# A change to a kernel

A Trainium2 kernel in raw Bass. Each change is traced through the code before it is run; then its result is given, and at the end why.

## The inputs

From the reference program:

~~~python
D_MODEL = 1024
BATCH = 1
SEQ = 512
DEPTH = 2
N_A = DEPTH // 2
N_B = DEPTH - N_A
N_HEADS = 16
HEAD_DIM = D_MODEL // N_HEADS
CONV_W = 31
FFN_DIM = 2816
FFN_CONV_W = 3
PLE_DIM = 256
Q_BLOCK = 128
LN_EPS = 1e-5
DN_ALPHA = (2.0 * DEPTH) ** 0.25
DN_BETA = (8.0 * DEPTH) ** -0.25
DEPTH_2 = 1
HEAD_DIM_2 = 64
ROPE_DIM = HEAD_DIM_2 // 4
ROPE_THETA = 500000.0
DIFF_HEADS = 4
DIFF_V_DIM = 2 * HEAD_DIM_2
NSA_HEADS = 8
NSA_KV_HEADS = 2
NSA_GROUP = NSA_HEADS // NSA_KV_HEADS
N_BRANCH = 3
CMP_BLOCK = 32
CMP_STRIDE = 16
CMP_HIDDEN = 4 * HEAD_DIM_2
SEL_BLOCK = 64
SEL_TOP_N = 16
WINDOW = 512
D_FF = 2816
SEL_Q_CHUNK = 64
MIX_WIDTH = DIFF_HEADS * DIFF_V_DIM + NSA_HEADS * HEAD_DIM_2
IN_SIZES = (DIFF_HEADS * 2 * HEAD_DIM_2, DIFF_HEADS * 2 * HEAD_DIM_2, DIFF_HEADS * DIFF_V_DIM,
            NSA_HEADS * HEAD_DIM_2) + (NSA_KV_HEADS * HEAD_DIM_2,) * 6 + (NSA_HEADS * N_BRANCH,)
IN_WIDTH = sum(IN_SIZES)
EPS = 1e-6
NEG_INF = -1e30
FORCE_SCORE = 1e9
def setup_inputs(seed=0):
    out = dict(first_inputs(seed))
    for name, value in second_inputs(seed + 1).items():
        if name != "x":
            out[name + "_2"] = value
    return out
def setup_inputs(seed=0):
    import zlib
    import numpy as np
    out = dict(_drawn_inputs(seed))
    spreads = {}
    factors = {'a_pw1_b': 4.302,
     'a_ln_g': 4.801,
     'a_ln_b': 4.452,
     'ffn_conv_b': 6.452,
     'lambda_k2_2': 40.875,
     'cmp_pe_k_2': 25.554,
     'a_pw2_b': 3.458}
    for name, (base, spread) in spreads.items():
        noise = np.random.default_rng([zlib.crc32(name.encode()), seed]).standard_normal(out[name].shape)
        drawn = base * np.exp(spread * noise) if base else spread * noise
        out[name] = jnp.asarray(drawn.astype(out[name].dtype))
    for name, factor in factors.items():
        out[name] = (out[name] * factor).astype(out[name].dtype)
    return out
~~~

## The kernel

This version passes the check below. Parts that the changes do not touch are left out, as marked.

~~~python
from contextlib import ExitStack
import concourse.bass as bass
from concourse import mybir
F32 = mybir.dt.float32
F32R = mybir.dt.float32r
BF16 = mybir.dt.bfloat16
ACT = mybir.ActivationFunctionType
ALU = mybir.AluOpType
AX_X = mybir.AxisListType.X
P = 128
S = 512
D = 1024
KT = D // P
LAST = KT - 1
F = 2816
FT = F // P
# ... lines 17 to 45 left out
SLOTS = 4
TAIL = 2
PAD = 2 * P
LEAD = SLOTS - 1
# ... lines 50 to 63 left out
CHUNK = {}
NCHUNKS = 0
for _n, _k in COUNTS:
    CHUNK[_n] = NCHUNKS
# ... lines 68 to 81 left out
ROWS = ["pw2_b", "mix_g0", "mix_b0", "ffn_g0", "ffn_b0", "mix_g1", "mix_b1", "ffn_g1", "ffn_b1", "ff1_post", "mix_post",
# ... lines 83 to 98 left out
NITEMS = len(ITEMS)
# ... lines 100 to 116 left out
PARTS = [(3,), (2, 0), (1,)]
# ... lines 118 to 122 left out
SEVEN_FROM = (2, 2, 4, 4)
SEVENS = [(FT - n) // 2 for n in SEVEN_FROM]
PAIRED = (1, 1, 2, 2)
QH = KT // 2
MIX_S1, MIX_S2, MIX_S3 = 1, 0, 2
def build_block(nc, ws, xT, xN, pT, params, consts, rope, w1, rows, out):
    with ExitStack() as ctx:
        def sb(name, shape, dt=F32):
            return ctx.enter_context(nc.sbuf_tensor(name, shape, dt))
        def sem(name):
            return ctx.enter_context(nc.semaphore(name))
# ... lines 134 to 136 left out
        raw, = overlay([("raw", [P, SLOTS, 1024], F32)])
        wL = sb("wL", [P, SLOTS, 1024], F32R)
# ... lines 139 to 204 left out
        def pc(name, n=0, w=1):
            return par[:, bass.ds(PCOL[name] + n, w)]
# ... lines 207 to 211 left out
        raw_loaded = [sem(f"raw_loaded{j}") for j in range(SLOTS)]
        high_ready = sem("high_ready")
        low_ready = sem("low_ready")
        chunk_done = sem("chunk_done")
# ... lines 216 to 226 left out
        log_ready = sem("log_ready")
        rstd_ready = sem("rstd_ready")
        normed = sem("normed")
# ... lines 230 to 236 stand in the diff
        pre_sum = sem("pre_sum")
        stat_step = sem("stat_step")
        post_std = sem("post_std")
# ... lines 240 to 269 left out
        h_made = sem("h_made")
        h_high = sem("h_high")
        h_ready = sem("h_ready")
# ... lines 273 to 278 stand in the diff
        product_done = sem("product_done")
        first_kept = sem("first_kept")
        seven_sum = sem("seven_sum")
# ... lines 282 to 349 left out
        def rope_parts(i):
            name, h = ITEMS[i][1:]
            ring = cosine[:, ROPES.index(i) % 2, :]
# ... lines 353 to 376 left out
        def seven_at(inst, t):
            return sum(a * b for a, b in zip(SEVENS[:inst], PAIRED)) + t
        def plain_gates(inst):
            return sum(SEVEN_FROM[:inst]) + sum(a for a, b in zip(SEVENS[:inst], PAIRED) if b == 1)
        def seven_lows(inst):
# ... lines 382 to 387 stand in the diff
            if n < 2:
                return tmpR[:, 4 + 2 * n, :], tmpR[:, 5 + 2 * n, :], tmp[:, 5 + 2 * n, :]
            return rowR[:, 0, :], rowR[:, 1, :], b_row[:, S:D]
        def half_bank(b):
            return ps[b][:, 0:S // 2]
        def x_quarter(t, kh, th):
# ... lines 394 to 399 stand in the diff
        @block.sync
        def _(sp_e):
            sp_e.dma_start(raw[:, 0, :], ws[0]).then_inc(raw_loaded[0], 16)
            for k in range(KT):
                sp_e.dma_start(tmp[:, k, :], xT[k * P:k * P + P, :]).then_inc(x_loaded[k], 16)
                if k == FIRST_TILES - 1:
                    sp_e.dma_start(raw[:, 1, :], ws[1]).then_inc(raw_loaded[1], 16)
            sp_e.dma_start(raw[:, 2, :], ws[2]).then_inc(raw_loaded[2], 16)
            sp_e.dma_start(con[:], consts).then_inc(in_loaded, 16)
            sp_e.dma_start(par[:], params).then_inc(in_loaded, 16)
            sp_e.dma_start(raw[:, 3, :], ws[3]).then_inc(raw_loaded[3], 16)
            def load(t, j):
                c = t * SLOTS + j
                sp_e.wait_ge(chunk_done, c - SLOTS + 1)
                sp_e.dma_start(raw[:, j, :], ws[bass.ds(c, 1)].rearrange("o p n -> (o p) n"))\
                    .then_inc(raw_loaded[j], 16)
            def shift(n):
                j = n % 2
                if n >= 2:
                    sp_e.wait_ge(conv_done, n - 1)
                sp_e.wait_ge(glu_banks_free, n + 3)
                for c in range(LANES):
                    g = gpad[GROUP * c:GROUP * c + GROUP, j, 0:WIDE]
                    windows = bass.AP(g.tensor, g.offset, [g.ap[0], (1, LANES), g.ap[1]])
                    sp_e.dma_start(shifted[:, j, c, :], windows).then_inc(g_shifted[j], 16)
            for n in range(KT):
                c = SLOTS + 2 * n
                load(c // SLOTS, c % SLOTS)
                if n < LAST:
# ... lines 429 to 439 stand in the diff
            for half in range(2):
                w = slice(half * S, half * S + S)
                sp_e.wait_ge(block_taken, 8 * FULL["down3"] + 2 * (QT - 1) + half + 1)
                sp_e.dma_start(out[(QT - 1) * P:QT * P, w], xr[:, QT - 1, w]).then_inc(out_done, 16)
            sp_e.wait_ge(out_done, 16 * (QT + 1))
        @block.gpsimd
        def _(pool):
            def split(t, j):
                pool.wait_ge(high_ready, t * SLOTS + (j + 1))
                pool.tensor_tensor(wL[:, j, :], raw[:, j, :], fp(wH[:, j, :]), ALU.subtract).then_inc(low_ready, 1)
            def conv_part(n):
                j = n % 2
                pool.wait_ge(conv_free, n + 1)
                for i in range(1, pool_taps(n)):
# ... lines 454 to 459 left out
                    pool.tensor_tensor(pool_sum[:, j, :], first, prods[:, i, :], ALU.add).then_inc(pool_added, 1)
            def splits(lo, hi):
                up, down = -(-lo // SLOTS) * SLOTS, hi // SLOTS * SLOTS
                for c in range(lo, up):
                    split(c // SLOTS, c % SLOTS)
                with pool.Fori(up // SLOTS, down // SLOTS) as t:
                    for j in range(SLOTS):
                        split(t, j)
                for c in range(down, hi):
                    split(c // SLOTS, c % SLOTS)
            def low_of_last_sum(u, j, t):
# ... lines 471 to 483 stand in the diff
                    for i in (d0, d0 + 1):
                        split(i // SLOTS, i % SLOTS)
                    return d0 + 2
                with pool.Fori(0, SEVENS[inst]) as t:
                    for i in (c + 2, c + 3):
                        pool.wait_ge(high_ready, t * SLOTS + (i + 1))
                        pool.tensor_tensor(wL[:, i % SLOTS, :], raw[:, i % SLOTS, :], fp(wH[:, i % SLOTS, :]), ALU.subtract)\
                            .then_inc(low_ready, 1)
                return CHUNK[f"down{inst}"] + 2
# ... lines 493 to 501 left out
            lo, hi = hybrid0 + LEAD, hybrid0 + LEAD + NITEMS
            begun = 2 * KT + SLOTS
            for inst in range(3):
                splits(begun, CHUNK[f"gateup{inst}"] + 2 * SEVEN_FROM[inst] + (2 if PAIRED[inst] == 1 else 0))
                begun = plain_splits(inst)
            splits(begun, lo)
            for i in ROPES:
                whole, high, low = rope_parts(i)
                pool.wait_ge(rope_high, ROPES.index(i) + 1)
                pool.tensor_tensor(low, whole, fp(high), ALU.subtract).then_inc(rope_low, 1)
            pool.wait_ge(low_ready, hi)
            splits(hi, CHUNK["gateup3"] + 2 * SEVEN_FROM[3])
            splits(plain_splits(3), NCHUNKS)
        @block.tensor
        def _(pe):
# ... lines 517 to 521 left out
            def tile_product(bank, c, slot, rH=xH, rL=xL):
# ... lines 523 to 526 left out
                mm.then_inc(chunk_done, 1)
            def first_pair(b0, b1, c):
                def tile(i, b, k):
# ... lines 530 to 532 left out
                    if k == KT - 1:
                        mm.then_inc(chunk_done, 1)
# ... lines 535 to 567 left out
            def first_chunks(outs, c, name, xname, src, turn_at, fill):
# ... lines 569 to 575 left out
                for h in range(2):
                    for k in range(KT):
# ... lines 578 to 582 left out
                        for i, b in enumerate(outs):
                            mm = three(b[:, HALF[h]], ((c + i) % SLOTS, slice(k * P, k * P + P)), xH[:, k, HALF[h]],
                                       xL[:, k, HALF[h]], k == 0, k == KT - 1)
                            if h == 1 and k == KT - 1:
                                mm.then_inc(chunk_done, 1)
# ... lines 588 to 592 left out
            def full_product(name, nk, rH, rL, ready, banks_free, begun=()):
                c0 = CHUNK[name]
                def one_k(k):
# ... lines 596 to 603 left out
                    mm.then_inc(chunk_done, 1)
                def last_chunks():
                    pe.wait_ge(low_ready, c0 + nk)
                    ready(nk - 1)
                    for q in range(QT):
                        for k in range(nk - TAIL, nk):
# ... lines 610 to 613 left out
                            if q == QT - 1:
                                mm.then_inc(chunk_done, 1)
# ... lines 616 to 683 left out
            def paired_products(inst, t, j):
                u = seven_at(inst, j)
                s0, s1 = ((CHUNK[f"gateup{inst}"] + 2 * SEVEN_FROM[inst] + 2 * j + i) % SLOTS for i in range(2))
# ... lines 687 to 721 left out
            def seven_products(inst, t):
                u = seven_at(inst, 0)
                s0, s1 = ((CHUNK[f"gateup{inst}"] + 2 * SEVEN_FROM[inst] + 2 + i) % SLOTS for i in range(2))
# ... lines 725 to 762 left out
            def ffn(inst, xname):
# ... lines 764 to 781 left out
                cp = c0 + 2 * SEVEN_FROM[inst]
# ... lines 783 to 1151 left out
            for h in range(DIFF_HEADS):
# ... lines 1153 to 1155 left out
                pe.wait_ge(rope_low, ROPES.index(8 + 3 * h) + 1)
# ... lines 1157 to 1165 left out
            for i in range(DIFF_HEADS, MAPS + 1):
                j, branch = (i - DIFF_HEADS) // 2, (i - DIFF_HEADS) % 2
                ends = j and not branch
                if i < MAPS:
                    pe.wait_ge(rope_low, ROPES.index(19 + j) + 1)
# ... lines 1171 to 1195 left out
        def _(act):
            def load_p(layer):
                act.dma_start(pf[:], pT[layer].rearrange("(k p) t -> p k t", p=P)).then_inc(p_loaded, 16)
            def high(c, t=0):
                act.wait_ge(raw_loaded[c % SLOTS], t * 16 + 16 * (c // SLOTS + 1))
                act.activation(wH[:, c % SLOTS, :], raw[:, c % SLOTS, :], ACT.Copy).then_inc(high_ready, 1)
            def high_after(c, t=0):
                act.wait_ge(chunk_done, t * SLOTS + (c + 1))
# ... lines 1204 to 1226 left out
            def conf_norm():
# ... lines 1228 to 1243 left out
                for q in range(QT):
                    t = slice(q * P, q * P + P)
                    for b in range(2):
                        act.wait_ge(c_back, 2 * q + b + 1)
                        for n in range(4 * b, 4 * b + 4):
                            o = n % 4 * P
                            act.activation(tmp[:, n, t], ps[2 * q + b][:, o:o + P], ACT.Silu, scale=pc("aln_g", n),
                                           bias=pc("aln_b", n)).then_inc(affine, 1)
                            if n % 2:
# ... lines 1253 to 1259 stand in the diff
                               bias=cc("eps", 2)[:, eps:eps + 1]).then_inc(stat_step, 1)
                steps[0] += 1
                act.wait_ge(stat_step, steps[0])
                ins = act.activation(figure(name, q, to), figure(name, q, 9), ACT.Exp, scale=-0.5)
# ... lines 1264 to 1268 left out
            def deviation(name, q):
# ... lines 1270 to 1274 left out
                act.sem_inc(post_std, 1)
# ... lines 1276 to 1282 left out
            def post_block(name, q):
                if q < QT - 1:
                    act.wait_ge(block_done, (QT - 1) * FULL[name] + q + 1)
                else:
                    act.wait_ge(chunk_done, CHUNK[name] + dict(COUNTS)[name])
# ... lines 1288 to 1291 left out
                act.sem_inc(post_std, 1)
# ... lines 1293 to 1322 left out
            def mix_norm(layer):
                name, xname = ("pw2", "wo")[layer], f"mix{layer}"
                c0 = CHUNK[f"ple{layer}"]
                def keep(q):
                    if q < QT - 1:
                        act.wait_ge(proj_done, (QT - 1) * layer + q + 1)
                    else:
                        act.wait_ge(chunk_done, c0 + 2)
# ... lines 1331 to 1347 left out
            def ple(layer):
# ... lines 1349 to 1355 left out
                for b in range(8):
                    if b < 7:
                        act.wait_ge(gate_done, 7 * layer + b + 1)
                    else:
                        act.wait_ge(chunk_done, c0 + KT + 2)
# ... lines 1361 to 1370 left out
            def ffn(inst):
# ... lines 1372 to 1374 left out
                cp = c0 + 2 * base
# ... lines 1376 to 1391 left out
                for f in range(base):
                    if PAIRED[inst] == 1 or c0 + 2 * f + LEAD < cp:
                        high_after(c0 + 2 * f)
                    else:
                        act.wait_ge(chunk_done, c0 + 2 * f + 1)
# ... lines 1397 to 1403 left out
                def seven_highs(t):
                    high(cs, t)
                    act.wait_ge(w_mixed, t * 4 + (4 * u + 2))
                    high(cs + 1, t)
                    act.wait_ge(w_mixed, t * 4 + (4 * u + 3))
                    high_mixed(MIX_S2)
                    high_mixed(MIX_S1)
                    if inst < 2:
                        act.wait_ge(w_mixed, t * 4 + (4 * u + 4))
                        high_mixed(MIX_S3)
                    act.wait_ge(chunk_done, t * 4 + (cp + 1))
                    plain_gate(0, t * 2 + base, t, base)
                    if inst >= 2:
                        act.wait_ge(w_mixed, t * 4 + (4 * u + 4))
                        high_mixed(MIX_S3)
                def seven_gates(t, last=False):
                    high(cp + 4, t)
                    act.wait_ge(product_done, t * 5 + (5 * u + 1))
                    act.activation(tmp[:, 3, HALF[0]], half_bank(6), ACT.Copy).then_inc(first_kept, 1)
                    if last:
                        act.wait_ge(product_done, t * 5 + (5 * u + 2))
                        high_h(0)
                    high(cp + 5, t)
                    act.wait_ge(chunk_done, t * 4 + (cs + 1))
# ... lines 1428 to 1431 left out
                    if last:
# ... lines 1433 to 1440 left out
                        act.activation(tmp[:, 1, HALF[1]], tmp[:, 1, HALF[1]], ACT.Silu).then_inc(seven_gate, 1)
                def high_h(f):
# ... lines 1443 to 1455 stand in the diff
                    ba, g, kept = half_bank(seven_banks(j)[0]), tmp[:, j, :], tmp[:, 2 + j, HALF[0]]
                    act.wait_ge(product_done, t * 10 + (5 * (u + j) + 1))
                    act.activation(kept, ba, ACT.Copy).then_inc(first_kept, 1)
                    if last:
                        high(d0)
                        act.wait_ge(product_done, t * 10 + (5 * (u + j) + 2))
# ... lines 1462 to 1465 left out
                    act.wait_ge(chunk_done, t * 4 + (cp + 2 * j + 1))
                    act.activation(g[:, HALF[0]], ba, ACT.Silu).then_inc(seven_gate, 1)
                    if last:
# ... lines 1469 to 1471 left out
                if PAIRED[inst] == 2:
                    paired_highs(0, 0)
                    with act.Fori(0, count - 1) as t:
# ... lines 1475 to 1477 left out
                    paired_gates(count - 1, 1, last=True)
                else:
                    with act.Fori(0, count - 1) as t:
# ... lines 1481 to 1483 left out
                    seven_gates(count - 1, last=True)
                high(d0 + 2)
                act.wait_ge(product_done, 5 * seven_at(inst + 1, 0))
                high_h(4)
                act.wait_ge(chunk_done, d0)
# ... lines 1489 to 1538 left out
            def copy_qkv(p, j, which):
                act.wait_ge(chunk_done, CHUNK["qkv"] + 3 * p + which + 1)
# ... lines 1541 to 1548 left out
                act.sem_inc(q_free, 1)
            def copy_values(p, j):
# ... lines 1551 to 1553 left out
                act.sem_inc(q_free, 1)
# ... lines 1555 to 1585 left out
            act.sem_inc(q_free, 1)
# ... lines 1587 to 1597 left out
            load_row("mix_g1", g_row)
# ... lines 1599 to 1603 left out
            load_row("ffn_g1", g_row)
            load_row("ffn_b1", b_row[:])
# ... lines 1606 to 1616 left out
            pre_block("down1", "ff1_pre", 3)
            high_after(CHUNK["gateup2"] - 1)
            high_tiles("ff1_pre", 1, 0, 4, gain="ff1_pre")
# ... lines 1620 to 1626 stand in the diff
                post_block(name, 0)
                post_block(name, 1)
                pre_block(name, xname, 0)
# ... lines 1630 to 1638 left out
            halve_row("ff1_post")
            ffn(2)
            post_and_pre("down2", "mix_pre", "hybrid")
            act.wait_ge(chunk_done, CHUNK["down2"] + FT)
# ... lines 1643 to 1650 left out
            def copy_turned_item(i):
# ... lines 1652 to 1657 left out
                else:
# ... lines 1659 to 1661 left out
                    if name == "dv":
                        act.wait_ge(item_read[b], FINISHED[i])
                        act.sem_inc(dv_ready, 1)
            def high_part(i):
                whole, high_, low = rope_parts(i)
                act.wait_ge(roped, ROPES.index(i) + 1)
# ... lines 1668 to 1785 left out
        def _(dve):
# ... lines 1787 to 1844 left out
            def shift_block(xname, q):
                dve.wait_ge(x_normed, QT * TURN[xname] + q + 1)
                dve.tensor_tensor(xr[:, q, :], xg[:, q, :], b_row[:], ALU.add).then_inc(res_step, 1)
# ... lines 1848 to 1852 left out
            def update_block(name, q):
# ... lines 1854 to 1858 left out
                for half in range(2):
                    w = slice(half * S, half * S + S)
                    dve.wait_ge(gained, 8 * POST_OF[name] + 2 * q + half + 1)
                    dve.scalar_tensor_tensor(xr[:, q, w], ps[2 * q + half], figure(name, q, 4), xr[:, q, w], ALU.mult,
                                             ALU.add).then_inc(block_taken, 1)
# ... lines 1864 to 1891 left out
            def mix_x(to, a, b, op):
                dve.tensor_tensor(sumX[:, to, :, :], a, b, op).then_inc(x_mixed, 1)
# ... lines 1894 to 1951 left out
            def ffn(inst, xname):
                c0 = CHUNK[f"gateup{inst}"]
                base, count = SEVEN_FROM[inst], SEVENS[inst]
                cp = c0 + 2 * base
                cs = cp + 2
                s0, s1 = cs % SLOTS, (cs + 1) % SLOTS
                u = seven_at(inst, 0)
                dve.sem_inc(h_made, 2)
                def older_taps(to, src, f, t, at):
                    dve.wait_ge(tap2, t * 2 + (FT * inst + at + 1))
                    for tap in (1, 0):
                        back = FCONV_W - 1 - tap
                        dve.scalar_tensor_tensor(to[:, back:S], src[:, 0:S - back], pc(f"fcw{inst}", f * FCONV_W + tap),
                                                 to[:, back:S], ALU.mult, ALU.add).then_inc(tap10, 1)
                        if tap == 1:
                            dve.wait_ge(tap10, t * 4 + (2 * FT * inst + 2 * at + 1))
                def plain_first(f):
# ... lines 1969 to 1971 left out
                    dve.wait_ge(chunk_done, c0 + 2 * f + 2)
                    dve.tensor_tensor(whole_h(f), ps[5 + 2 * (f % 2)][:], tmp[:, f % 2, :], ALU.mult).then_inc(h_made, 1)
                def paired_sums(t, j):
                    c = cp + 2 * j
                    s0, s1 = c % SLOTS, (c + 1) % SLOTS
                    parts = [mixed_parts(j % 2, n) for n in range(3)]
# ... lines 1978 to 2009 stand in the diff
                    low_mixed(MIX_S1, 2)
                if inst >= 2:
# ... lines 2012 to 2025 left out
                def mix_weights(t):
                    for s, c in ((s0, cs), (s1, cs + 1)):
                        dve.wait_ge(raw_loaded[s], t * 16 + 16 * (c // SLOTS + 1))
                    a11, a12 = raw[:, s0, 0:S], raw[:, s0, S:2 * S]
                    a21, a22 = raw[:, s1, 0:S], raw[:, s1, S:2 * S]
                    sums = [sumW[:, n, 1, :] for n in range(3)]
                    dve.tensor_tensor(sums[MIX_S1], a11, a21, ALU.add).then_inc(w_mixed, 1)
                    dve.wait_ge(w_mixed, t * 4 + (4 * u + 1))
                    dve.tensor_tensor(a21, a21, a22, ALU.add).then_inc(w_mixed, 1)
                    dve.wait_ge(w_mixed, t * 4 + (4 * u + 2))
                    dve.tensor_tensor(sums[MIX_S2], a21, a11, ALU.add).then_inc(w_mixed, 1)
                    dve.wait_ge(w_mixed, t * 4 + (4 * u + 3))
                    dve.tensor_tensor(sums[MIX_S3], sums[MIX_S2], a12, ALU.add).then_inc(w_mixed, 1)
                    def low_slot(s, c):
                        dve.wait_ge(high_ready, t * 4 + (c + 1))
                        dve.tensor_tensor(wL[:, s, :], raw[:, s, :], fp(wH[:, s, :]), ALU.subtract).then_inc(seven_low, 1)
                    def low_mixed(n, made):
                        dve.wait_ge(w_mix_high, t * 3 + (3 * u + made))
                        dve.tensor_tensor(mixW[:, n, 1, :], sums[n], fp(mixW[:, n, 0, :]), ALU.subtract).then_inc(seven_low, 1)
                    dve.wait_ge(w_mixed, t * 4 + (4 * u + 4))
# ... lines 2046 to 2052 left out
                def plain_h(t):
                    dve.wait_ge(gate_act, t + (plain_gates(inst) + base + 1))
                    dve.wait_ge(chunk_done, t * 4 + (cp + 2))
                    dve.tensor_tensor(whole_h(t * 2 + base), ps[5][:], tmp[:, 0, :], ALU.mult).then_inc(h_made, 1)
                def seven_h(t, last=False):
# ... lines 2058 to 2062 left out
                    dve.wait_ge(product_done, t * 5 + (5 * u + 2))
                    dve.tensor_tensor(w, half_bank(7), kept, ALU.subtract).then_inc(seven_sum, 1)
                    dve.wait_ge(product_done, t * 5 + (5 * u + 3))
                    dve.wait_ge(seven_sum, t * 5 + (5 * u + 1))
                    dve.tensor_tensor(kept, w, half_bank(4), ALU.subtract).then_inc(seven_sum, 1)
                    dve.wait_ge(product_done, t * 5 + (5 * u + 4))
                    dve.wait_ge(seven_sum, t * 5 + (5 * u + 2))
                    dve.tensor_tensor(h[:, HALF[1]], half_bank(5), kept, ALU.add).then_inc(seven_sum, 1)
                    if last:
                        low_h(0)
                    dve.wait_ge(product_done, t * 5 + (5 * u + 5))
# ... lines 2074 to 2076 left out
                    dve.wait_ge(chunk_done, t * 4 + (cs + 2))
                    dve.tensor_tensor(h[:, HALF[0]], half_bank(5), w, ALU.add).then_inc(seven_sum, 1)
# ... lines 2079 to 2085 left out
                def paired_h(t, j, last=False):
                    h = whole_h(t * 2 + (base + j))
                    v = u + j
# ... lines 2089 to 2095 stand in the diff
                        dve.wait_ge(product_done, t * 10 + (5 * v + n))
# ... lines 2097 to 2109 stand in the diff
                    dve.tensor_tensor(h[:, HALF[1]], be, kept, ALU.add).then_inc(seven_sum, 1)
                    if last:
                        low_h(0)
                    else:
                        low_mixed(MIX_S2, 1)
                        low_slot(1)
                    produced(5)
                    dve.tensor_tensor(g[:, HALF[1]], bc, w, ALU.subtract).then_inc(seven_sum, 1)
                    if not last:
                        low_mixed(MIX_S1, 2)
                    dve.wait_ge(chunk_done, t * 4 + (cp + 2 * j + 2))
                    dve.tensor_tensor(h[:, HALF[0]], be, w, ALU.add).then_inc(seven_sum, 1)
# ... lines 2122 to 2124 left out
                if PAIRED[inst] == 2:
                    with dve.Fori(0, count - 1) as t:
# ... lines 2127 to 2129 left out
                    paired_h(count - 1, 1, last=True)
                else:
                    with dve.Fori(0, count - 1) as t:
# ... lines 2133 to 2137 left out
                    seven_h(count - 1, last=True)
# ... lines 2139 to 2141 left out
            dve.sem_inc(conv_free, 2)
            sums = (ps[6][:], ps[7][:])
            steps = dve_taps(0) + 2
            def finish_conv(n):
                dve.wait_ge(conv_done, n + 1)
                dve.wait_ge(taps, steps * n + dve_taps(n) + 2)
                dve.tensor_tensor(tmp[:, n, :], tmp[:, n, :], ps[4 + n % 2][:], ALU.add).then_inc(conv_free, 1)
                dve.wait_ge(conv_free, n + 3)
                dve.sem_inc(src_ready, 1)
            def gate(n):
                j = n % 2
                dve.wait_ge(glu_sig, n + 1)
                dve.wait_ge(chunk_done, 2 * n + 2)
# ... lines 2155 to 2158 left out
                dve.scalar_tensor_tensor(gpad[:, j, CONV_W - 1:], ps[2 * j + 1][:], pc("pw1_ba", n), sq[j],
                                         ALU.add, ALU.mult).then_inc(glu_banks_free, 1)
            for n in range(KT):
# ... lines 2162 to 2165 left out
                for i in range(dve_taps(n)):
# ... lines 2167 to 2174 left out
                    if i == 0:
                        ins = dve.tensor_scalar(sums[0], g, w, pc("dw_b", n), ALU.mult, ALU.add)
                    elif i == 1:
                        ins = dve.tensor_scalar(sums[1], g, w, None, ALU.mult)
                    else:
                        ins = dve.scalar_tensor_tensor(sums[i % 2], g, w, sums[i % 2], ALU.mult, ALU.add)
# ... lines 2181 to 2185 left out
                dve.tensor_tensor(tmp[:, n, :], sums[0], pool_sum[:, j, :], ALU.add).then_inc(taps, 1)
                dve.wait_ge(taps, steps * n + dve_taps(n) + 1)
                dve.tensor_tensor(tmp[:, n, :], sums[1], tmp[:, n, :], ALU.add).then_inc(taps, 1)
            finish_conv(KT - 1)
# ... lines 2190 to 2210 stand in the diff
                    centre_block("down0", q)
            low_tiles("ffn0", 0, 0, 2, shift="ffn_b0")
            centre_block("down0", 3)
            low_tiles("ffn0", 0, 2, 4, shift="ffn_b0")
            low_tiles("ffn0", 1, 0, 4, shift="ffn_b0")
            for q in range(QT):
                finish_block("down0", q)
            def scan(p, n, h, i, qt, o, w):
                dve.wait_ge(rest_ready, p * 6 + (2 * n + h + 1))
                left = ps[2 * n + h][:, o:o + w][:, ::-1]
                dve.tensor_tensor_scan(left, left, zero[:, 0:1].broadcast_to([P, w]), 1.0, ALU.mult, ALU.add)\
# ... lines 2222 to 2233 left out
            def pair(p, bank, more=True):
# ... lines 2235 to 2244 left out
                m = bass.ds(p, 1)
# ... lines 2246 to 2251 left out
            low_keys(0)
            with dve.Fori(0, KT - 1) as p:
                pair(p, value_bank(0))
# ... lines 2255 to 2271 stand in the diff
            finish_block("down1", 0)
            centre_block("down1", 1)
            finish_block("down1", 1)
# ... lines 2275 to 2296 left out
            dve.tensor_reduce(st[:, 128:130], st[:, 0:2 * DH].rearrange("p (a d) -> p a d", a=2), AX_X, ALU.add)\
                .then_inc(lam_steps, 1)
            hybrid0 = CHUNK["hybrid"]
            def take_item(i):
                kind, name, h = ITEMS[i]
                b = item_bank(i)
                dve.wait_ge(chunk_done, hybrid0 + i + 1)
# ... lines 2304 to 2316 left out
            def finish_copy(i):
                dve.wait_ge(chunk_done, hybrid0 + i + 1)
                b = item_bank(i)
                blk = (blk_k, blk_v)[i]
                for odd in range(2):
                    r = slice(DH * odd, DH * odd + DH)
                    for g in range(2):
                        src = ps[b][DH * g:DH * g + DH, :].rearrange("p (c s two) -> p s c two", s=8, two=2)
                        for half in range(2):
                            pe_ = par[r, PCOL[("pe_k", "pe_v")[i]] + 8 * half:][:, 0:8]\
                                .unsqueeze(2).broadcast_to([DH, 8, NC])
                            dve.tensor_tensor(blk[r, 8 * half:8 * half + 8, g, :], src[:, :, half:half + NC, odd], pe_,
                                              ALU.add).then_inc(item_read[b], 1)
                dve.wait_ge(item_read[b], FINISHED[i])
                dve.sem_inc(blocks_ready, 1)
            def finish_rope(i):
# ... lines 2333 to 2337 left out
                dve.tensor_tensor(rope_parts(i)[0], ps[b], cosine[:, r % 2, :], ALU.add).then_inc(item_read[b], 1)
                dve.wait_ge(item_read[b], FINISHED[i])
                dve.sem_inc(roped, 1)
# ... lines 2341 to 2376 left out
            def maxima(i):
                for t, qt in enumerate(TILES):
                    last = [part for part in PARTS if qt in part][0]
                    for m in range(2):
                        dve.wait_ge(s_ready[m], QT * i + max(SCORE_POS[i >= DIFF_HEADS][m].index(q)
# ... lines 2382 to 2384 left out
            def combine(h):
# ... lines 2386 to 2397 left out
                for t, qt in enumerate(TILES):
                    f = slice(PROB_COL[qt], PROB_COL[qt] + qt * P + P)
                    dve.wait_ge(scaled, QT * h + t + 1)
                    dve.scalar_tensor_tensor(prob[:, 0, f], prob[:, 0, f], st[:, 16 + 2 * t:17 + 2 * t], prob[:, 1, f],
                                             ALU.mult, ALU.add).then_inc(weights_ready, 1)
            def scale_weights(i):
                j, branch = (i - DIFF_HEADS) // 2, (i - DIFF_HEADS) % 2
                base = 2 * DIFF_HEADS + 3 * (i - DIFF_HEADS)
                for step, (lo, hi) in enumerate(((0, 2), (2, 6), (6, 8))):
                    dve.wait_ge(p_exp, 8 * i + hi)
                    dve.reciprocal(st[:, 16 + lo:16 + hi], st[:, 8 + lo:8 + hi]).then_inc(coef_ready, 1)
# ... lines 2409 to 2426 left out
            def compressed_maxima():
                dve.wait_ge(cmp_scored, 2)
                dve.wait_ge(pads_ready, 3)
                for g in range(2):
                    dve.tensor_tensor(pc_n[:, :, :, g, 0:NC],
                                      ps[6 + g].rearrange("p (q j c) -> p q j c", j=4, q=QT)[:, :, :, 0:NC],
                                      over_pairs("cadd"), ALU.add).then_inc(cmp_steps, 1)
# ... lines 2434 to 2438 left out
            def compressed_weights():
                dve.wait_ge(cmp_exp, 1)
                dve.tensor_reduce(st[:, 192:224], cmaps, AX_X, ALU.add).then_inc(cmp_sum, 1)
# ... lines 2442 to 2472 left out
            for i in range(DIFF_HEADS, MAPS + 1):
# ... lines 2474 to 2489 left out
                if ends:
                    n = 2 * j - 2
                    dve.wait_ge(x_high, XV["mixer"] + n + 1)
                    dve.scalar_tensor_tensor(xL[:, n, :], ps[sum_bank(j)], pc("subln"), fp(xH[:, n, :]), ALU.mult,
                                             ALU.subtract).then_inc(x_ready, 1)
# ... lines 2495 to 2501 stand in the diff
            update_block("wout", 3)
            low_tiles("ff2_pre", 0, 2, 4, gain="ff2_pre")
# ... lines 2504 to 2508 left out
def lay_out(inputs):
# ... lines 2510 to 2516 left out
    def mixed(*ws):
        return np.stack([by_output(w) for w in ws], axis=1).reshape(-1, P, KT * P)
# ... lines 2519 to 2528 left out
    parts = [mixed(a["a_pw1_w"][0][:, D:], a["a_pw1_w"][0][:, :D]), by_k(a["a_pw2_w"][0])]
# ... lines 2530 to 2538 left out
    ws = np.concatenate(parts, axis=0)
# ... lines 2540 to 2573 left out
    rows = np.stack([np.broadcast_to(row[n], (P, D)) for n in ROWS])
# ... lines 2575 to 2615 left out
~~~

## The check

Each version is built for the chip and then run in the instruction-level simulator with its race detector on. The run must end, and the outputs must be finite and agree with the reference within bounds. A version can fail by a data race, a semaphore race, a deadlock, NaN or inf, wrong values, a read of memory that it has not written, or a refusal by the build. The simulator fills memory that was never written with NaN and refuses most reads of bytes that still belong to an earlier tile.

## Change 1, to the kernel above

~~~diff
--- before.py
+++ after.py
@@ -230,7 +230,8 @@
         affine = sem("affine")
         block_done = sem("block_done")
         block_taken = sem("block_taken")
-        row_loaded = {n: sem(f"row_{n}") for n in ROWS}
+        gain_row_loaded = sem("gain_row_loaded")
+        shift_row_loaded = sem("shift_row_loaded")
         row_halved = sem("row_halved")
         neg_mean = sem("neg_mean")
         post_sum = sem("post_sum")
@@ -273,6 +274,10 @@
         x_mixed = sem("x_mixed")
         x_mix_high = sem("x_mix_high")
         w_mixed = sem("w_mixed")
+        w_added = [sem(f"w_added{j}") for j in range(2)]
+        parts_begun = sem("parts_begun")
+        part_loaded = [sem(f"part_loaded{j}") for j in range(2)]
+        part_added = [sem(f"part_added{j}") for j in range(2)]
         w_mix_high = sem("w_mix_high")
         seven_low = sem("seven_low")
         late_low = sem("late_low")
@@ -382,6 +387,10 @@
             return 5 * seven_at(2, 0) + 4 * (seven_at(inst, 0) - seven_at(2, 0))
         def seven_banks(j):
             return (2, 3, 0, 1) if j == 0 else (6, 7, 4, 5)
+        def paired_before(inst):
+            return seven_at(inst, 0) - seven_at(2, 0)
+        def mixes_before(inst):
+            return 4 * seven_at(2, 0) + 2 * paired_before(inst)
         def mixed_parts(j, n):
             if j:
                 return mixW[:, n, 0, :], mixW[:, n, 1, :], sumW[:, n, 1, :]
@@ -394,6 +403,13 @@
             return t[:, QH * kh:QH * kh + QH, HALF[th]]
         def whole_h(f):
             return hW[:, bass.ds(f, 1), :].rearrange("p o t -> p (o t)")
+        GAIN_ROWS = ["mix_g0", "ffn_g0", "mix_g1", "ffn_g1", "ff1_post", "mix_post", "ff2_post"]
+        SHIFT_ROWS = ["pw2_b", "mix_b0", "ffn_b0", "mix_b1", "ffn_b1"]
+        def row_there(engine, name):
+            if name in GAIN_ROWS:
+                engine.wait_ge(gain_row_loaded, 16 * GAIN_ROWS.index(name) + 16)
+            else:
+                engine.wait_ge(shift_row_loaded, 16 * SHIFT_ROWS.index(name) + 16)
         block = ctx.enter_context(nc.Block())
         def fp(ap):
             return ap.bitcast(F32)
@@ -429,11 +445,43 @@
                     load(c // SLOTS, c % SLOTS + 1)
                 shift(n)
             load(c // SLOTS, c % SLOTS + 1)
-            with sp_e.Fori(1 + 2 * KT // SLOTS, NCHUNKS // SLOTS) as t:
-                for j in range(SLOTS):
-                    load(t, j)
-            for j in range(NCHUNKS % SLOTS):
-                load(NCHUNKS // SLOTS, j)
+            def loads(lo, hi):
+                up, down = -(-lo // SLOTS) * SLOTS, hi // SLOTS * SLOTS
+                if up >= down:
+                    for c in range(lo, hi):
+                        load(c // SLOTS, c % SLOTS)
+                    return
+                for c in range(lo, up):
+                    load(c // SLOTS, c % SLOTS)
+                with sp_e.Fori(up // SLOTS, down // SLOTS) as t:
+                    for j in range(SLOTS):
+                        load(t, j)
+                for c in range(down, hi):
+                    load(c // SLOTS, c % SLOTS)
+            def load_part(inst, t, j):
+                c = CHUNK[f"gateup{inst}"] + 2 * SEVEN_FROM[inst] + 2 * j
+                sp_e.wait_ge(product_done, t * 10 + (5 * seven_at(inst, j) - 6))
+                sp_e.dma_start(mixed_parts(j, MIX_S1)[2], ws[bass.ds(t * SLOTS + c, 1), :, 0:S].rearrange("o p n -> (o p) n"))\
+                    .then_inc(part_loaded[j], 16)
+            def load_tile(inst, t, j):
+                c = CHUNK[f"gateup{inst}"] + 2 * SEVEN_FROM[inst] + 2 * j
+                load_part(inst, t, j)
+                for i in (c, c + 1):
+                    sp_e.wait_ge(chunk_done, t * SLOTS + (i - SLOTS + 1))
+                    sp_e.dma_start(raw[:, i % SLOTS, :], ws[bass.ds(t * SLOTS + i, 1)].rearrange("o p n -> (o p) n"))\
+                        .then_inc(raw_loaded[i % SLOTS], 16)
+            begun = SLOTS + 2 * KT
+            for inst in (2, 3):
+                cp = CHUNK[f"gateup{inst}"] + 2 * SEVEN_FROM[inst]
+                loads(begun, cp + 2)
+                load_part(inst, 0, 0)
+                loads(cp + 2, cp + SLOTS)
+                load_part(inst, 0, 1)
+                with sp_e.Fori(1, SEVENS[inst]) as t:
+                    for j in range(2):
+                        load_tile(inst, t, j)
+                begun = CHUNK[f"down{inst}"]
+            loads(begun, NCHUNKS)
             for q in range(QT - 1):
                 sp_e.wait_ge(block_taken, 8 * FULL["down3"] + 2 * q + 2)
                 sp_e.dma_start(out[q * P:q * P + P, :], xr[:, q, :]).then_inc(out_done, 16)
@@ -471,13 +519,28 @@
                 high, low, whole = mixed_parts(j % 2, MIX_S3)
                 pool.wait_ge(w_mix_high, t * 6 + (3 * (u + j) + 3))
                 pool.tensor_tensor(low, whole, fp(high), ALU.subtract).then_inc(late_low, 1)
+            def add_parts(inst, j, t):
+                c = CHUNK[f"gateup{inst}"] + 2 * SEVEN_FROM[inst] + 2 * (j % 2)
+                s, i, n = (c + 1) % SLOTS, j % 2, t + j // 2
+                pool.wait_ge(raw_loaded[s], n * 16 + 16 * ((c + 1) // SLOTS + 1))
+                pool.sem_inc(parts_begun, 1)
+                pool.dma_start(raw[:, s, 0:S], raw[:, s, S:2 * S], accum_op=ALU.add).then_inc(w_added[i], 16)
+                pool.wait_ge(part_loaded[i], n * 16 + (8 * paired_before(inst) + 16))
+                pool.sem_inc(parts_begun, 1)
+                pool.dma_start(mixed_parts(i, MIX_S1)[2],
+                               ws[bass.ds(n * SLOTS + (c + 1), 1), :, 0:S].rearrange("o p n -> (o p) n"),
+                               accum_op=ALU.add).then_inc(part_added[i], 16)
             def plain_splits(inst):
                 c = CHUNK[f"gateup{inst}"] + 2 * SEVEN_FROM[inst] + 2
                 if PAIRED[inst] == 2:
                     u = seven_at(inst, 0)
+                    add_parts(inst, 0, 0)
+                    add_parts(inst, 1, 0)
                     low_of_last_sum(u, 0, 0)
                     with pool.Fori(0, SEVENS[inst] - 1) as t:
+                        add_parts(inst, 2, t)
                         low_of_last_sum(u, 1, t)
+                        add_parts(inst, 3, t)
                         low_of_last_sum(u, 2, t)
                     low_of_last_sum(u, 1, SEVENS[inst] - 1)
                     d0 = CHUNK[f"down{inst}"]
@@ -1253,7 +1316,8 @@
                                 act.wait_ge(affine, KT * q + n + 1)
                                 act.activation(cH[:, n - 1:n + 1, t], tmp[:, n - 1:n + 1, t], ACT.Copy).then_inc(c_high, 1)
             def load_row(name, to):
-                act.dma_start(to, rows[ROWS.index(name)]).then_inc(row_loaded[name], 16)
+                loaded = gain_row_loaded if name in GAIN_ROWS else shift_row_loaded
+                act.dma_start(to, rows[ROWS.index(name)]).then_inc(loaded, 16)
             steps = [0]
             def inverse_std(name, q, total, to, eps):
                 act.activation(figure(name, q, 9), figure(name, q, total), ACT.Ln, scale=1.0 / D,
@@ -1443,13 +1507,17 @@
                     act.activation(hH[:, f:f + 2, :], hW[:, f:f + 2, :], ACT.Copy).then_inc(h_high, 2)
                 def paired_highs(t, j):
                     c = cp + 2 * j
+                    m = j % 2
+                    of_parity = t * 16 + (8 * paired_before(inst) + 16 * (j // 2) + 16)
                     high(c, t)
-                    act.wait_ge(w_mixed, t * 8 + (4 * (u + j) + 2))
+                    act.wait_ge(w_added[m], of_parity)
                     high(c + 1, t)
-                    act.wait_ge(w_mixed, t * 8 + (4 * (u + j) + 3))
-                    for n, made in ((MIX_S2, 3), (MIX_S1, 1), (MIX_S3, 4)):
+                    act.wait_ge(w_mixed, t * 4 + (mixes_before(inst) + 2 * j + 1))
+                    for n in (MIX_S2, MIX_S1, MIX_S3):
+                        if n == MIX_S1:
+                            act.wait_ge(part_added[m], of_parity)
                         if n == MIX_S3:
-                            act.wait_ge(w_mixed, t * 8 + (4 * (u + j) + 4))
+                            act.wait_ge(w_mixed, t * 4 + (mixes_before(inst) + 2 * j + 2))
                         high_part, _, whole = mixed_parts(j % 2, n)
                         act.activation(high_part, whole, ACT.Copy).then_inc(w_mix_high, 1)
                 def paired_gates(t, j, last=False):
@@ -1620,7 +1688,7 @@
             act.wait_ge(res_step, RES_STEPS[3])
             load_row("ff1_post", g_row)
             def halve_row(name):
-                act.wait_ge(row_loaded[name], 16)
+                row_there(act, name)
                 act.activation(g_row, g_row, ACT.Copy, scale=0.5).then_inc(row_halved, 1)
             def post_and_pre(name, xname, following):
                 high(CHUNK[following] + 1)
@@ -1978,32 +2046,26 @@
                     a11, a12 = raw[:, s0, 0:S], raw[:, s0, S:2 * S]
                     a21, a22 = raw[:, s1, 0:S], raw[:, s1, S:2 * S]
                     def made(n):
-                        dve.wait_ge(w_mixed, t * 8 + (4 * (u + j) + n))
-                    def first_two():
-                        for s, i in ((s0, c), (s1, c + 1)):
-                            dve.wait_ge(raw_loaded[s], t * 16 + 16 * (i // SLOTS + 1))
-                        dve.tensor_tensor(parts[MIX_S1][2], a11, a21, ALU.add).then_inc(w_mixed, 1)
+                        dve.wait_ge(w_mixed, t * 4 + (mixes_before(inst) + 2 * j + n))
+                    def two_sums():
+                        dve.wait_ge(raw_loaded[s0], t * 16 + 16 * (c // SLOTS + 1))
+                        dve.wait_ge(w_added[j % 2], t * 16 + (8 * paired_before(inst) + 16 * (j // 2) + 16))
+                        dve.tensor_tensor(parts[MIX_S2][2], a21, a11, ALU.add).then_inc(w_mixed, 1)
                         made(1)
-                        dve.tensor_tensor(a21, a21, a22, ALU.add).then_inc(w_mixed, 1)
-                    def last_two():
-                        made(2)
-                        dve.tensor_tensor(parts[MIX_S2][2], a21, a11, ALU.add).then_inc(w_mixed, 1)
-                        made(3)
                         dve.tensor_tensor(parts[MIX_S3][2], parts[MIX_S2][2], a12, ALU.add).then_inc(w_mixed, 1)
                     def low_slot(n):
                         if n == 0:
-                            made(4)
+                            made(2)
                         s = (s0, s1)[n]
                         dve.wait_ge(high_ready, t * 4 + (c + n + 1))
                         dve.tensor_tensor(wL[:, s, :], raw[:, s, :], fp(wH[:, s, :]), ALU.subtract).then_inc(seven_low, 1)
                     def low_mixed(n, at):
                         dve.wait_ge(w_mix_high, t * 6 + (3 * (u + j) + at))
                         dve.tensor_tensor(parts[n][1], parts[n][2], fp(parts[n][0]), ALU.subtract).then_inc(seven_low, 1)
-                    return first_two, last_two, low_slot, low_mixed
+                    return two_sums, low_slot, low_mixed
                 def first_sums():
-                    first_two, last_two, low_slot, low_mixed = paired_sums(0, 0)
-                    first_two()
-                    last_two()
+                    two_sums, low_slot, low_mixed = paired_sums(0, 0)
+                    two_sums()
                     low_slot(0)
                     low_mixed(MIX_S2, 1)
                     low_slot(1)
@@ -2089,7 +2151,7 @@
                     ba, bb, bc, be = (half_bank(b) for b in seven_banks(j))
                     kept, w, g = tmp[:, 2 + j, HALF[0]], tmp[:, 2 + j, HALF[1]], tmp[:, j, :]
                     if not last:
-                        first_two, last_two, low_slot, low_mixed = paired_sums(t, j + 1)
+                        two_sums, low_slot, low_mixed = paired_sums(t, j + 1)
                     def summed(n):
                         dve.wait_ge(seven_sum, t * 10 + (5 * v + n))
                     def produced(n):
@@ -2097,13 +2159,11 @@
                     dve.wait_ge(first_kept, t * 2 + (v + 1))
                     produced(2)
                     dve.tensor_tensor(w, bb, kept, ALU.subtract).then_inc(seven_sum, 1)
-                    if not last:
-                        first_two()
                     produced(3)
                     summed(1)
                     dve.tensor_tensor(kept, w, bc, ALU.subtract).then_inc(seven_sum, 1)
                     if not last:
-                        last_two()
+                        two_sums()
                         low_slot(0)
                     produced(4)
                     summed(2)
@@ -2190,21 +2250,21 @@
             conf_norm()
             ple_parts(0)
             dve.wait_ge(xN_loaded, 16 * QT)
-            dve.wait_ge(row_loaded["pw2_b"], 16)
+            row_there(dve, "pw2_b")
             for q in range(QT):
                 dve.scalar_tensor_tensor(xr[:, q, :], xr[:, q, :], ALPHA, b_row[:], ALU.mult, ALU.add).then_inc(res_step, 1)
             dve.wait_ge(res_step, QT)
-            dve.wait_ge(row_loaded["mix_g0"], 16)
+            row_there(dve, "mix_g0")
             for q in range(QT):
                 add_block("pw2", q)
                 centre_block("pw2", q)
             for h in range(2):
                 low_tiles("mix0", h, 0, 4, shift="mix_b0")
-            dve.wait_ge(row_loaded["mix_b0"], 16)
+            row_there(dve, "mix_b0")
             ple(0)
             ffn(0, "mix0")
-            dve.wait_ge(row_loaded["ffn_g0"], 16)
-            dve.wait_ge(row_loaded["ffn_b0"], 16)
+            row_there(dve, "ffn_g0")
+            row_there(dve, "ffn_b0")
             for q in range(QT):
                 add_block("down0", q)
                 if q < 3:
@@ -2255,17 +2315,17 @@
             pair(KT - 1, value_bank(KT - 1), more=False)
             ple_parts(1)
             dve.wait_ge(res_step, RES_STEPS[1])
-            dve.wait_ge(row_loaded["mix_g1"], 16)
+            row_there(dve, "mix_g1")
             for q in range(QT):
                 add_block("wo", q, ALPHA)
                 centre_block("wo", q)
             for h in range(2):
                 low_tiles("mix1", h, 0, 4, shift="mix_b1")
-            dve.wait_ge(row_loaded["mix_b1"], 16)
+            row_there(dve, "mix_b1")
             ple(1)
             ffn(1, "mix1")
-            dve.wait_ge(row_loaded["ffn_g1"], 16)
-            dve.wait_ge(row_loaded["ffn_b1"], 16)
+            row_there(dve, "ffn_g1")
+            row_there(dve, "ffn_b1")
             add_block("down1", 0)
             centre_block("down1", 0)
             add_block("down1", 1)
@@ -2495,7 +2555,7 @@
                     dve.wait_ge(x_high, XV["mixer"] + n + 2)
                     dve.tensor_tensor(xL[:, n + 1, :], ps[sum_bank(j - 1)], fp(xH[:, n + 1, :]), ALU.subtract)\
                         .then_inc(x_ready, 1)
-            dve.wait_ge(row_loaded["mix_post"], 16)
+            row_there(dve, "mix_post")
             for q in range(3):
                 update_block("wout", q)
             low_tiles("ff2_pre", 0, 0, 2, gain="ff2_pre")
~~~

### Trace

1. Hunks in order.
   - Twelve row semaphores become `gain_row_loaded` and `shift_row_loaded`.
   - New: `w_added[2]`, `parts_begun`, `part_loaded[2]`, `part_added[2]`.
   - New: `paired_before`, `mixes_before`, `row_there`.
   - SP: chunk loads are cut around the paired tiles, and `load_part` DMAs the first half of chunk c into the S1 buffer.
   - Pool: `add_parts` issues two accumulating DMAs per tile, a21 += a22 inside raw, and S1 += a21 from `ws`.
   - ACT: `load_row` picks one of two semaphores; `paired_highs` gets new waits.
   - ACT: `halve_row` waits through `row_there`.
   - DVE: four sums per paired tile become two (`two_sums`); row waits are renamed.

2. Constants. FT=22, SEVEN_FROM=(2,2,4,4), so SEVENS=(10,10,9,9). seven_at(2,0)=20 and seven_at(3,0)=38. paired_before is 0 and 18. mixes_before(2)=80, which matches 20 tiles of four increments in insts 0 and 1. mixes_before(3)=80+36=116, and inst 2 gives 18 tiles times 2=36. The `w_mixed` values agree.

3. Are the SP chunks complete? The old loop began at t=5, chunk 20; `begun = SLOTS + 2*KT` is 20. With cp=gateup2+8, `loads(20, cp+2)`, `loads(cp+2, cp+4)`, then `Fori(1, 9)` with two tiles of two chunks gives cp+4 to cp+35. down2 = gateup2+44 = cp+36. Nothing is skipped or repeated. In the short call, cp%4=0 gives up=down=cp+4 and cp%4=1 gives up=down=cp+3. Both take the straight branch.

4. Per-parity counters. For inst 3, n=0, Pool waits `part_loaded` at 8*18+16=160; inst 2 gave 9*16=144 and this load is the tenth. ACT and DVE wait `w_added` at the same 160. In the loop, `add_parts(inst,2,t)` has n=t+1 and waits (t+1)*16+16. ACT with j=2 waits t*16+16+16. At t=7 both are 144, the ninth. `raw_loaded` at n*16+16*((c+1)//4+1) names chunk c+1+4n, and the `ws` index is the same chunk.

5. Does `load_part` overwrite S1 low weights that PE still reads? For j=0 the target is `tmp[:, 7, :]`, with low at `tmpR[:, 7, :]`; the names suggest the same bytes. The wait is product_done >= 5(v)-6 = 5(v-2)+4, the fourth product of the previous tile of this parity. The PE lines are left out, but the sums tell the roles. Product 2 is taken against kept (S2). Product 3 in bc is shared by h[1] and g[1], so it is a21+a22. Product 4 in be is shared by h[1] and h[0], so it is S1. Product 5 returns to bc, so it is S3, whose low part comes late from Pool. The lows are also made in the order slot 0, S2, slot 1, S1. The Trainium skill states that matmuls complete in program order, so the fourth increment ends the S1 read. The value fits.

6. Is the first part load of an instance too early? At inst 2, j=0 the count 94 was passed long before, in inst 1. It stands after `loads(..., cp+2)`, whose last wait is chunk_done >= cp-2, three plain tiles done. Plain tile 2 reuses bank 5, which DVE frees in `plain_first(0)`; DVE's earlier block work precedes that in its program. Any older DVE use of `tmp[:, 7, :]` is therefore behind it, provided the left-out PE bank wait is there. For j=1 the bound is chunk_done >= cp. The `sumW` overlay is left out; what shares its bytes cannot be checked from the print.

7. The Pool DMAs. `accum_op` on `pool.dma_start` is the SWDGE form, which the Trainium skill requires for accumulation. Raw is F32 and `ws` already loads into it uncast. tmp and `sumW` are read without `fp`, so they appear to be F32 too and no HWDGE cast arises. Neither DMA touches PSUM. The first has source columns S..2S and destination 0..S, disjoint, each element named once.

8. The skill warns that an accumulate loses any write landing between its read and its write. For raw: Pool waits `raw_loaded`, and only reads may follow until `w_added`. SP reloads the slot after chunk_done, which needs high(c+1), which waits `w_added`. For S1: Pool waits `part_loaded`, ACT waits `part_added` before the S1 high, DVE waits that high (`at`=2) before the low, and PE product 4 precedes the next load. The two DMAs have different destinations and different semaphores, and the second reads a21 from DRAM, so a21 already being altered in raw does no harm. S1=a11+a21 as before.

9. DVE reads. `two_sums` reads a11 and a12 after raw_loaded[s0], and the altered a21 after `w_added`. Then `made(1)` separates S2 from S3. `low_slot(0)` waits `made(2)`. ACT waits +1 for S2 and +2 for S3. Its S1 high overwrites tmpR 6 only after the +1 wait, and DVE makes that sum after `produced(3)` of tile v, so product 4 of tile v-2+1=v-1 is past. No count remains from the old four.

10. Can the new Pool order deadlock? Pool runs add(0), add(1), last(0), add(2), last(1), add(3), last(2). add(v+1) needs chunks of tile v+1, hence chunk_done of tile v-1, and product 4 of v-1. Tile v-1 needs last(v-1), issued earlier. DVE in tile v waits w_added(v+1), ahead of last(v) on Pool. last(v) waits the S3 high of tile v, which needs two_sums(v), made in tile v-1. ACT must copy kept(v) before the highs of v+1; lines 1462-1465 are left out, but the same order was needed when w_mixed(v+1) came after `first_kept`.
    At the start, add(1) needs chunk_done >= cp, all plain tiles, whose splits Pool has already issued. At the end Pool adds 2+2*8=18 tiles, and SP loads 2+16=18 parts. No cycle shows.

11. Shared row semaphores: can two loads be in flight on one? The skill warns that another DMA's partial increments can fill a count. All gain rows go to `g_row` and shift rows to `b_row`, so each load must follow the readers of the last row, which waited for it. Seen examples: `load_row("ff1_post")` after res_step RES_STEPS[3], and DVE's waits on ffn_g1. The printed loads keep list order, mix_g1, ffn_g1, ff1_post, with ffn_b1 the one shift row printed; the others are left out. Gain and shift loads together are on different semaphores. ff1_post waits 80, the fifth gain row; mix_post waits 96.

12. `parts_begun` is only incremented and nobody waits. Semaphores go down by five net: twelve out, two plus seven in is nine, so by three; the first figure is corrected. No SBUF is added. `two_sums` is bound in `paired_h` only when not last and used only there; `first_sums` unpacks three of three.

13. Weighing. No counter, chunk, order or operand fault appears. The riskiest access is SP's early write into the S1 buffer, closed by `sp_e.wait_ge(product_done, t * 10 + (5 * seven_at(inst, j) - 6))` in steady state and by the preceding chunk loads at each start. The residue is the unseen overlay of `sumW` and the unseen row loads, which would give a race. The forecast is a pass.

Verdict before the run: it passes the check (chance of passing: 80 in 100).

### Result

The version passed the check. It also gave the right result on a Trainium2 chip.

## Why change 1 passed

A near version failed with a data race:

~~~text
RaceCondition: Single-core race (core 0)
WRITE(raw) without proper synchronization with prior op READ(wL) which is PE instruction #6828, but this WRITE is only synchronized with PE instructions through #6825. The current op is SDMA packets on HWDGE queue of SP (qSPDynamicHW) engines 0,1,2,3,4,5,6,7,8,9,10,11,12,13,14,15 (#264 on engine 0).
Prior Instruction I-6125 :  PE Matmult out=[dt.float32@banks_set+1024:[[4096, 128], [1, 256]]] in=[dt.float32r@xH_set:[[4096, 128], [1, 256]], dt.float32r@wL_set:[[4096, 128], [1, 128]]] start_tensor_calc=False stop_tensor_calc=False tile_size=(128, 128) tile_position=(0, 0) 
[cut]
~~~

From that version to this one:

~~~diff
--- before.py
+++ after.py
@@ -464,11 +464,11 @@
                 sp_e.dma_start(mixed_parts(j, MIX_S1)[2], ws[bass.ds(t * SLOTS + c, 1), :, 0:S].rearrange("o p n -> (o p) n"))\
                     .then_inc(part_loaded[j], 16)
-            def load_early(inst, t, j):
+            def load_tile(inst, t, j):
                 c = CHUNK[f"gateup{inst}"] + 2 * SEVEN_FROM[inst] + 2 * j
-                sp_e.wait_ge(seven_low, t * 8 + (seven_lows(inst) + 4 * j - 4))
+                load_part(inst, t, j)
                 for i in (c, c + 1):
+                    sp_e.wait_ge(chunk_done, t * SLOTS + (i - SLOTS + 1))
                     sp_e.dma_start(raw[:, i % SLOTS, :], ws[bass.ds(t * SLOTS + i, 1)].rearrange("o p n -> (o p) n"))\
                         .then_inc(raw_loaded[i % SLOTS], 16)
-                load_part(inst, t, j)
             begun = SLOTS + 2 * KT
             for inst in (2, 3):
@@ -480,5 +480,5 @@
                 with sp_e.Fori(1, SEVENS[inst]) as t:
                     for j in range(2):
-                        load_early(inst, t, j)
+                        load_tile(inst, t, j)
                 begun = CHUNK[f"down{inst}"]
             loads(begun, NCHUNKS)
~~~

The easiest place to break is the reload of a weight slot in the paired tiles. A tile uses two of the four slots, so chunk i overwrites the slot of chunk i-4, two tiles earlier. `load_tile` waits for that chunk with `sp_e.wait_ge(chunk_done, t * SLOTS + (i - SLOTS + 1))`, and PE raises `chunk_done`.

The near version's `load_early` waited only on `seven_low`, at `t * 8 + (seven_lows(inst) + 4 * j - 4)`. With 4(2t+j-1) lows of the instance finished, DVE has made the lows through the tile two earlier. That says nothing about PE having read them.

The message names exactly this pair: an SP DMA `WRITE(raw)` against a PE `READ(wL)`, instruction #6828, with the write ordered only through #6825. Since the checker sets a write of `raw` against a read of `wL`, the two likely share bytes; the `overlay` body is left out. The rule comes from the message and the code: bytes may be refilled only after their last reader, here PE.

The S1 buffer has its own guard, `product_done` in `load_part`, placed first in `load_tile`. The accumulating DMAs wait for `raw_loaded` and `part_loaded`, and the readers of their results wait for `w_added` and `part_added`.

The trace in hindsight. The forecast was right. Step 8 comes nearest to deciding it: "SP reloads the slot after chunk_done". It justified this through the high copy, though, and never named PE's reads of `wL`, which likely share the bytes of `raw`; step 13 then ranked the S1 load as riskiest. Step 12's "down by five net" is false: twelve go and nine come, so three fewer, as it then says. The other counts hold on recount: 80 and 116, 160, 94, 18 parts. Step 5's product roles were inferred with the PE lines left out. Steps 6 and 11 rested on the unseen `sumW` overlay and row loads; the pass settles these for the simulator, and the separate chip run gave the right result.

To carry over. When a refill of a weight slot is moved to another semaphore, check that the new count covers PE's last read of the low parts too, since a count of lows made does not show they were consumed, and check whether the raw and low tensors share bytes.
